# A change to a kernel

A Trainium2 kernel in Tile. Each change is traced through the code before it is run; then its result is given, and at the end why.

## The inputs

From the reference program:

~~~python
D_MODEL = 2048
BATCH = 1
SEQ = 256
DEPTH = 2
HEAD_DIM = 128
ROT_DIM = HEAD_DIM // 4
ROPE_THETA = 500000.0
NORM_EPS = 1e-6
D_FF = 4 * D_MODEL
D_PLE = 256
N_A_LAYERS = DEPTH // 2
N_B_LAYERS = DEPTH - N_A_LAYERS
QBLOCK = 128
NEG_INF = -1e30
FORCE_SCORE = 1e9
TINY = 1e-20
DILATED_GROUPS = ((128, 1), (512, 4), (2048, 16))
HEADS_PER_GROUP_A = D_MODEL // (2 * HEAD_DIM)
NSA_HEADS = D_MODEL // HEAD_DIM
NSA_KV_GROUPS = 4
CMP_LEN = 32
CMP_STRIDE = 16
CMP_HIDDEN = 2 * HEAD_DIM
SLC_LEN = 64
SLC_TOP_N = 16
WIN_LEN = 512
N_NSA_BRANCH = 3
kernel_name = "yoco_dilated_nsa_hybrid"
_drawn_inputs = setup_inputs
def setup_inputs(seed: int = 0) -> dict:
    key = jax.random.key(seed)
    ks = jax.random.split(key, 24)
    f32 = jnp.float32
    def nrm(k, shape, fan_in, scale=1.0):
        return jax.random.normal(k, shape, f32) * (scale * fan_in ** -0.5)
    def gain(k, shape):
        return 1.0 + 0.02 * jax.random.normal(k, shape, f32)
    GA = len(DILATED_GROUPS)
    a_in_cols = 3 * GA * HEADS_PER_GROUP_A * HEAD_DIM
    a_out_rows = HEADS_PER_GROUP_A * HEAD_DIM
    b_q_cols = NSA_HEADS * HEAD_DIM + N_NSA_BRANCH * NSA_HEADS
    kv_cols = 6 * NSA_KV_GROUPS * HEAD_DIM
    return {
        "x": jax.random.normal(ks[0], (BATCH, SEQ, D_MODEL), f32),
        "p": jax.random.normal(ks[1], (DEPTH, BATCH, SEQ, D_PLE), f32),
        "a_w_in": nrm(ks[2], (N_A_LAYERS, D_MODEL, a_in_cols), D_MODEL),
        "a_w_out": nrm(ks[3], (N_A_LAYERS, a_out_rows, D_MODEL), a_out_rows),
        "b_w_qg": nrm(ks[4], (N_B_LAYERS, D_MODEL, b_q_cols), D_MODEL),
        "b_w_out": nrm(ks[5], (N_B_LAYERS, NSA_HEADS * HEAD_DIM, D_MODEL), NSA_HEADS * HEAD_DIM),
        "kv_norm_g": gain(ks[6], (D_MODEL,)),
        "w_kv_shared": nrm(ks[7], (D_MODEL, kv_cols), D_MODEL),
        "cmp_pe_k": 0.1 * jax.random.normal(ks[8], (CMP_LEN, HEAD_DIM), f32),
        "cmp_w1_k": nrm(ks[9], (CMP_LEN * HEAD_DIM, CMP_HIDDEN), CMP_LEN * HEAD_DIM),
        "cmp_w2_k": nrm(ks[10], (CMP_HIDDEN, HEAD_DIM), CMP_HIDDEN, 2.0),
        "cmp_pe_v": 0.1 * jax.random.normal(ks[11], (CMP_LEN, HEAD_DIM), f32),
        "cmp_w1_v": nrm(ks[12], (CMP_LEN * HEAD_DIM, CMP_HIDDEN), CMP_LEN * HEAD_DIM),
        "cmp_w2_v": nrm(ks[13], (CMP_HIDDEN, HEAD_DIM), CMP_HIDDEN, 2.0),
        "attn_norm_g": gain(ks[14], (DEPTH, D_MODEL)),
        "mlp_norm_g": gain(ks[15], (DEPTH, D_MODEL)),
        "mlp_w1": nrm(ks[16], (DEPTH, D_MODEL, D_FF), D_MODEL),
        "mlp_w2": nrm(ks[17], (DEPTH, D_FF, D_MODEL), D_FF, 0.5),
        "ple_norm_g": gain(ks[18], (DEPTH, D_MODEL)),
        "ple_w_gate": nrm(ks[19], (DEPTH, D_MODEL, D_MODEL), D_MODEL),
        "ple_w_proj": nrm(ks[20], (DEPTH, D_PLE, D_MODEL), D_PLE, 0.5),
        "final_norm_g": gain(ks[21], (D_MODEL,)),
    }
def setup_inputs(seed=0):
    import zlib
    import numpy as np
    out = dict(_drawn_inputs(seed))
    spreads = {}
    factors = {'kv_norm_g': 6.148,
     'cmp_pe_k': 4.098,
     'attn_norm_g': 6.448,
     'mlp_norm_g': 3.634,
     'ple_norm_g': 64.0,
     'final_norm_g': 7.596,
     'cmp_pe_v': 8.0}
    for name, (base, spread) in spreads.items():
        noise = np.random.default_rng([zlib.crc32(name.encode()), seed]).standard_normal(out[name].shape)
        drawn = base * np.exp(spread * noise) if base else spread * noise
        out[name] = __import__('jax').numpy.asarray(drawn.astype(out[name].dtype))
    for name, factor in factors.items():
        out[name] = (out[name] * factor).astype(out[name].dtype)
    return out
~~~

## The kernel

This version passes the check below. Parts that the changes do not touch are left out, as marked.

~~~python
import math
from contextlib import ExitStack
import numpy as np
import concourse.bass as bass
import concourse.tile as tile
from concourse import mybir
from concourse._compat import with_exitstack
F32 = mybir.dt.float32
F32R = mybir.dt.float32r
AF = mybir.ActivationFunctionType
ALU = mybir.AluOpType
P = 128
D = 2048
T = 256
KT = D // P
DH = 128
EPS = 1e-6
SCALE = DH ** -0.5
NEG = -1e30
TINY = 1e-20
HA = 8
NGA = 3
HB = 16
GB = 4
NFB = 4
CH = 1024
ROPE_SWAP = [(j + 16) % 32 for j in range(32)]
DMA_AHEAD = 7
SPLIT_AHEAD = 3
RAW_BUFS, HI_BUFS, LO_BUFS = 4, 6, 5
G_ATTN, G_MLP, G_PLE, G_KV, G_FIN = 0, 2, 4, 6, 7
def f32(ap):
    return ap.bitcast(F32)
class Program:
    def __init__(self):
        self.steps, self.active, self.waiting, self.after = [], [], [], []
    def op(self, fn):
        self.steps.append((None, fn))
    def chunk(self, src, fn):
        self.steps.append((src, fn))
    def collect(self, fn):
        kept, self.steps = self.steps, []
        fn()
        got, self.steps = self.steps, kept
        return got
    def advance(self):
        started, self.waiting = self.waiting, []
        going = []
        for g in self.active + started:
            try:
                (self.after if next(g) == "tensor" else going).append(g)
            except StopIteration:
                pass
        self.active = going
    def finish_tensor(self):
        after, self.after = self.after, []
        for g in after:
            self.begin(g)
    def until(self, cond):
        for _ in range(100):
            if cond():
                return
            self.advance()
            self.finish_tensor()
        raise RuntimeError("a step waits for what no earlier step makes")
    def begin(self, g):
        try:
            next(g)
            self.active.append(g)
        except StopIteration:
            pass
    def run(self, load, copy, sub):
        srcs = [s for s, _ in self.steps if s is not None]
        raw, hi, lo = {}, {}, {}
        loaded = at = copied = subbed = 0
        for src, fn in self.steps:
# ... lines 77 to 84 left out
            ahead = max(0, min(SPLIT_AHEAD, at - KT // 2 + 2))
            while loaded < len(srcs) and loaded <= at + DMA_AHEAD:
                if loaded >= RAW_BUFS and loaded - RAW_BUFS >= subbed:
                    break
                raw[loaded] = load(loaded, srcs[loaded])
                loaded += 1
            while copied < loaded and copied <= at + ahead + (ahead > 0):
                hi[copied] = copy(copied, raw[copied])
                copied += 1
            while subbed < copied and subbed <= at + ahead:
                lo[subbed] = sub(subbed, raw.pop(subbed), hi[subbed])
                subbed += 1
            if not starting:
                self.advance()
            self.waiting += fn(hi.pop(at), lo.pop(at)) or []
            self.finish_tensor()
            at += 1
        self.until(lambda: not self.active and not self.waiting)
@with_exitstack
def kernel_body(ctx: ExitStack, tc: tile.TileContext, a: dict, out: bass.AP):
    nc = tc.nc
    ctx.enter_context(tc.manual_schedule())
    prog = Program()
    const = ctx.enter_context(tc.tile_pool(name="const", bufs=1))
    xpool = ctx.enter_context(tc.tile_pool(name="x", bufs=1))
    stat = ctx.enter_context(tc.tile_pool(name="stat", bufs=2))
    tmp = ctx.enter_context(tc.tile_pool(name="tmp", bufs=2))
    xap = ctx.enter_context(tc.tile_pool(name="xa", bufs=KT))
    wpool = ctx.enter_context(tc.tile_pool(name="w", bufs=4))
    pspool = ctx.enter_context(tc.tile_pool(name="ps", bufs=1, space=bass.MemoryType.PSUM))
    cur = {}
    def open_pool(key):
        es = ExitStack()
        cur[key] = es.enter_context(tc.tile_pool(name=key, reuse_waits="tile", bufs=1))
        cur[key + "/es"] = es
    def close_pool(key):
        cur.pop(key)
        cur.pop(key + "/es").close()
    def bank():
        return pspool.tile([P, 512], F32, tag="mm", name="mm", bufs=4)
    def banks2():
        return pspool.tile([P, 2, 512], F32, tag="at", name="at", bufs=2)
    gains = const.tile([P, 8, KT], F32, name="gains")
    nc.scalar.dma_start(gains, a["gains"])
    xp = [xpool.tile([P, 2 * T], F32, name=f"x{j}") for j in range(KT // 2)]
    x = [xp[k // 2][:, k % 2 * T:(k % 2 + 1) * T] for k in range(KT)]
    ones = const.tile([P, P], F32, name="ones")
    nc.vector.memset(ones, 1.0)
    ident = const.tile([P, P], F32, name="ident")
    ropeC = const.tile([32, T], F32, name="ropeC")
    ropeS = const.tile([32, T], F32, name="ropeS")
    pair = const.tile([P, 64], F32, name="pair")
    warm = const.tile([P, 1], F32, name="warm")
    nc.scalar.copy(warm, ones[:, :1])
    def load_x(j, half=None):
        c = slice(0, 2 * T) if half is None else slice(half * T, (half + 1) * T)
        nc.sync.dma_start(xp[j][:, c], a["xT"][:, j * 2 * T:(j + 1) * 2 * T][:, c])
    def load(n, src):
        t = wpool.tile([P, CH], F32, tag="raw", name="raw", bufs=RAW_BUFS)
        for c in pieces(n):
            nc.sync.dma_start(t[:, c], src[:, c])
        if n < KT // 2 - 1:
            load_x(n + 1)
        return t
    def pieces(n):
        return [slice(0, CH // 2), slice(CH // 2, CH)] if n == 0 else [slice(0, CH)]
    def copy(n, t):
        hi = wpool.tile([P, CH], F32R, tag="hi", name="whi", bufs=HI_BUFS)
        for c in pieces(n):
            nc.scalar.copy(hi[:, c], t[:, c])
        return hi
    def sub(n, t, hi):
        lo = wpool.tile([P, CH], F32R, tag="lo", name="wlo", bufs=LO_BUFS)
        for c in pieces(n):
            nc.vector.tensor_sub(lo[:, c], t[:, c], f32(hi)[:, c])
        return lo
    class Norm:
        def __init__(self):
            self.acc, self.n, self.done, self.r = None, 0, 0, None
        def square(self, k, eng=None):
            s = stat.tile([P, T], F32, tag="acc", name="acc") if self.n == 0 else \
                tmp.tile([P, T], F32, tag="sq", name="sq", bufs=3)
            if self.n == 0:
                self.acc = s
            if eng is None:
                nc.scalar.activation(s, x[k], AF.Square)
            else:
                eng.tensor_mul(s, x[k], x[k])
            self.n += 1
            return s
        def add(self, s, eng=None):
            if s is not self.acc:
                (eng or nc.vector).tensor_add(self.acc, self.acc, s)
            self.done += 1
        def column(self, parts):
            ps = banks2()[:, 0, :] if parity[0] else bank()
            for j in range(2):
                for i, p in enumerate(parts):
                    nc.tensor.matmul(ps[:, j:j + 1], p[:, j * P:(j + 1) * P], ones[:, :1],
                                     start=i == 0, stop=i == len(parts) - 1)
            return ps
        def root(self, ps):
            self.v, self.z = (stat.tile([P, 2], F32, tag=n, name=n) for n in ("sv", "sz"))
            nc.vector.tensor_scalar(self.v, ps[:, :2], 1.0 / D, EPS, op0=ALU.mult, op1=ALU.add)
            nc.scalar.activation(self.z, self.v, AF.Sqrt)
        def invert(self):
            v, z = self.v, self.z
            y, r = (stat.tile([P, 2], F32, tag=n, name=n) for n in ("sy", "col"))
            nc.vector.reciprocal(y, z)
            nc.vector.tensor_mul(z, y, y)
            nc.vector.scalar_tensor_tensor(z, z, -0.5, v, op0=ALU.mult, op1=ALU.mult)
            nc.vector.scalar_tensor_tensor(r, z, 1.5, y, op0=ALU.add, op1=ALU.mult)
            self.diag = stat.tile([P, T], F32, tag="diag", name="diag", bufs=1)
            for j in range(2):
                nc.vector.tensor_scalar_mul(self.diag[:, j * P:(j + 1) * P], ident, r[:, j:j + 1])
            self.col = r
        def spread(self, ps):
            nc.tensor.matmul(ps[:, 128:128 + T], ones, self.diag, start=True, stop=True)
            return ps[:, 128:128 + T]
        def factor(self, roped=False):
            while self.done < KT:
                yield
            yield "tensor"
            ps = self.column([self.acc])
            yield
            self.root(ps)
            yield
            self.invert()
            yield "tensor"
            rp = self.spread(ps)
            yield
            r = stat.tile([P, T], F32, tag="sr", name="sr", bufs=1)
            nc.scalar.copy(r, rp)
            if roped:
                yield
                self.rc = stat.tile([P, T], F32, tag="rc", name="rc", bufs=1)
                self.rs = stat.tile([32, T], F32, tag="rs", name="rs", bufs=1)
                nc.vector.tensor_mul(self.rs, r[:32, :], ropeS)
                nc.vector.tensor_copy(self.rc, r)
                nc.vector.tensor_mul(self.rc[:32, :], r[:32, :], ropeC)
            self.r = r
        @property
        def rb(self):
            return self.r
    def split_hi(k, gi):
        t = xap.tile([P, 2 * T], F32R, tag="xa", name="xa")
        nc.scalar.activation(t[:, :T], x[k], AF.Identity, scale=gains[:, gi, k:k + 1])
        return t
    def split_lo(t, k, gi):
        nc.vector.scalar_tensor_tensor(t[:, T:], x[k], gains[:, gi, k:k + 1], f32(t[:, :T]),
                                       op0=ALU.mult, op1=ALU.subtract)
    def split_x(k, gi, to):
        t = split_hi(k, gi)
        yield
        split_lo(t, k, gi)
        to[k] = t
    def renorm(k, gi, to, norm):
        t = split_hi(k, gi)
        s = norm.square(k)
        yield
        split_lo(t, k, gi)
        to[k] = t
        norm.add(s)
    def have(acts, k):
        prog.until(lambda: acts[k] is not None)
        return acts[k]
    def mm_tile(ps, hi, lo, col, rhs, first, last):
        nc.tensor.matmul(ps, hi[:, col:col + P], rhs, start=first, stop=False)
        nc.tensor.matmul(ps[:, :T], lo[:, col:col + P], rhs[:, :T], start=False, stop=last)
    def sum_halves(ps):
        s = tmp.tile([P, T], F32, tag="es", name="es", bufs=4)
        nc.scalar.copy(s, ps[:, :T])
        t = tmp.tile([P, T], F32, tag="et", name="et", bufs=7)
        nc.vector.tensor_add(t, ps[:, T:], s)
        return t
    parity = [0]
    def four_banks():
        parity[0] ^= 1
        if parity[0]:
            return [bank() for _ in range(4)]
        return [p[:, i, :] for p in (banks2(), banks2()) for i in range(2)]
    def delayed(g, n):
        for _ in range(n):
            yield
        yield from g
    def quad(src, nk, acts, done, hooks=None, single_ring=False, late=False):
        st = []
        for c in range(nk // 2):
            def step(hi, lo, c=c):
                if c == 0:
                    st.extend([bank() for _ in range(4)] if single_ring else four_banks())
                for i in range(2):
                    have(acts, 2 * c + i)
                for f in range(4):
                    for i in range(2):
                        k = 2 * c + i
                        mm_tile(st[f], hi, lo, i * 512 + f * P, acts[k], k == 0, k == nk - 1)
                if c < nk // 2 - 1:
                    return []
                return [delayed(done(f, st[f]), f // 2 if late else 0) for f in range(4)]
            prog.chunk(src(c), step)
            for fn in (hooks or {}).get(c, ()):
                prog.op(fn)
    def single(src, acts, done, mid=(), ring=bank, one_half=False):
        st = []
        for c in range(2):
            def step(hi, lo, c=c):
                if c == 0:
                    st.append(ring())
                for i in range(8):
# ... lines 295 to 302 left out
                    mm_tile(st[0], hi, lo, i * P, have(acts, k), k == 0, k == KT - 1)
                return [done(st[0])] if c else []
            prog.chunk(src(c), step)
            if c == 0:
                for fn in mid:
                    prog.op(fn)
    def token_major(src, acts, done, hooks=None, ring=bank):
        st = []
        for c in range(KT // 2):
            def step(hi, lo, c=c):
                if c == 0:
                    if ring is bank:
                        st.extend([bank(), bank()])
                    else:
                        b = banks2()
                        st.extend([b[:, 0, :], b[:, 1, :]])
                for i in range(2):
# ... lines 320 to 322 left out
                    for j in range(2):
# ... lines 324 to 326 left out
                        nc.tensor.matmul(st[j], xh, wl, start=False, stop=k == KT - 1)
                return [done(j, st[j]) for j in range(2)] if c == KT // 2 - 1 else []
            prog.chunk(src(c), step)
            for fn in (hooks or {}).get(c, ()):
                prog.op(fn)
    def to_head(ps, norm, dst, roped, mark, late=0):
        t = sum_halves(ps)
        for _ in range(1 + late):
            yield
        while norm.r is None:
            yield
        if callable(dst):
            dst = dst()
        if not roped:
            nc.vector.tensor_mul(dst, t, norm.rb)
        else:
            sh = tmp.tile([32, T], F32, tag="rsh", name="rsh", bufs=2)
            nc.vector.stream_shuffle(sh, t[:32, :], ROPE_SWAP)
            nc.vector.tensor_mul(dst, t, norm.rc)
            nc.vector.tensor_mul(sh, sh, norm.rs)
            nc.vector.tensor_add(dst[:32, :], dst[:32, :], sh)
        mark()
    def split_to(dst, src):
        nc.scalar.copy(dst[:, :T], src)
        yield
        nc.vector.tensor_sub(dst[:, T:], src, f32(dst[:, :T]))
    def add_to_x(k, ps):
        nc.vector.tensor_add(x[k], ps[:, :T], x[k])
        nc.vector.tensor_add(x[k], ps[:, T:], x[k])
    def new_x():
        return [None] * KT
    def out_proj(src, nk, oT, gi, to, norm, hooks, single_ring):
        for q in range(4):
            def done(f, ps, q=q):
                add_to_x(4 * q + f, ps)
                yield
                yield from renorm(4 * q + f, gi, to, norm)
            quad(lambda c, q=q: src[q * (nk // 2) + c], nk, oT, done, hooks if q == 0 else None,
                 single_ring and q == 0, True)
            if q == 0 and single_ring:
                prog.op(lambda: parity.__setitem__(0, 1))
    def mlp(layer, xg, norm, to, norm2):
        for b in range(NFB):
            h = [None] * 16
            for q in range(4):
                def done(f, ps, q=q, h=h):
                    t = sum_halves(ps)
                    yield
                    while norm.r is None:
                        yield
                    nc.vector.scalar_tensor_tensor(t, t, 0.0, norm.rb, op0=ALU.max, op1=ALU.mult)
                    yield
                    nc.scalar.activation(t, t, AF.Square)
                    ht = cur["h"].tile([P, 2 * T], F32R, tag="h", name="h", bufs=20)
                    yield from split_to(ht, t)
                    h[4 * q + f] = ht
                base = layer * 128 + (b * 4 + q) * 8
                quad(lambda c, base=base: a["w1"][base + c], KT, xg, done,
                     {4: [norm.factor]} if b == 0 and q == 0 else None, late=True)
            for q in range(4):
                def done(f, ps, q=q, b=b):
                    k = 4 * q + f
                    add_to_x(k, ps)
                    if b == NFB - 1:
                        yield
                        yield from renorm(k, G_PLE + layer, to, norm2)
                base = layer * 128 + (b * 4 + q) * 8
                quad(lambda c, base=base: a["w2"][base + c], 16, h, done, late=True)
    def load_p(layer, to):
        for k in range(2):
            s = cur["h"].tile([P, T], F32, tag="ps", name="ps", bufs=2)
            nc.gpsimd.dma_start(s, a["pT"][layer][:, k * T:(k + 1) * T])
            t = cur["h"].tile([P, 2 * T], F32R, tag="pg", name="pg", bufs=2)
            yield
            yield from split_to(t, s)
            to[k] = t
    def ple(layer, pg, xg, norm, nxt, norm2, last):
        pj = [None] * KT
        def last_gate(ps):
            k = KT - 1
            prog.until(lambda: norm2.done == k)
            t = tmp.tile([P, T], F32, tag="et", name="et", bufs=7)
            nc.vector.tensor_mul(t, ps[:, :T], norm.rb)
            nc.scalar.activation(t, t, AF.Sigmoid)
            nc.scalar.activation(warm, ones[:, :1], AF.Sqrt)
            nc.vector.tensor_mul(t, t, pj[k])
            nc.vector.tensor_add(x[k], x[k], t)
            s = norm2.square(k, nc.vector)
            col = norm2.column([norm2.acc, s])
            norm2.root(col)
            nc.scalar.activation(x[k], x[k], AF.Identity, scale=gains[:, G_FIN, k:k + 1])
            norm2.invert()
            r = norm2.spread(col)
            for i, (k0, n) in enumerate([(0, 1), (1, 1)] + [(2 * j, 2) for j in range(1, KT // 2)]):
                y = xp[k0 // 2][:, k0 % 2 * T:(k0 % 2 + n) * T]
                y3 = y.rearrange("p (n t) -> p n t", t=T)
                nc.vector.tensor_mul(y3, y3, r[:, None, :].to_broadcast([P, n, T]))
                (nc.sync, nc.scalar)[i % 2].dma_start(out[:, k0 * T:(k0 + n) * T], y)
            return
            yield
        def gate_done(k, ps):
            t = sum_halves(ps)
            for _ in range(k % 4 // 2):
                yield
            while norm.r is None:
                yield
            nc.vector.tensor_mul(t, t, norm.rb)
            yield
            nc.scalar.activation(t, t, AF.Sigmoid)
            yield
            nc.vector.tensor_mul(t, t, pj[k])
            nc.vector.tensor_add(x[k], x[k], t)
            yield
            if last or k < 12:
                s = norm2.square(k)
                if last:
                    nc.scalar.activation(x[k], x[k], AF.Identity, scale=gains[:, G_FIN, k:k + 1])
                yield
                norm2.add(s)
            else:
                yield from renorm(k, G_KV, nxt, norm2)
        for q in range(4):
            def proj_done(f, ps, q=q):
                s = tmp.tile([P, T], F32, tag="es", name="es", bufs=4)
                nc.scalar.copy(s, ps[:, :T])
                t = cur["h"].tile([P, T], F32, tag="pj", name="pj", bufs=8)
                nc.vector.tensor_add(t, ps[:, T:], s)
                pj[4 * q + f] = t
                return
                yield
            quad(lambda c, q=q: a["w_proj"][layer * 4 + q], 2, pg, proj_done)
            hooks = {4: [norm.factor]} if q == 0 else {}
            if q == 3 and not last:
                for c in range(6):
                    hooks[c] = [lambda k=k: split_x(k, G_KV, nxt) for k in (2 * c, 2 * c + 1)]
            if q == 3 and last:
                for f in range(4):
                    single(lambda c, f=f: a["w_gl"][2 * f + c], xg,
                           (lambda ps, k=12 + f: gate_done(k, ps)) if f < 3 else last_gate,
                           ring=lambda: banks2()[:, 0, :], one_half=f == 3)
            else:
                quad(lambda c, q=q: a["w_gate"][layer * 32 + q * 8 + c], KT, xg,
                     lambda f, ps, q=q: gate_done(4 * q + f, ps), hooks)
    n_a0, n_m0, n_p0, n_b1, n_m1, n_p1, n_fin = (Norm() for _ in range(7))
    x_a0, x_m0, x_p0, x_kv, x_a1, x_m1, x_p1 = (new_x() for _ in range(7))
    def start0():
        load_x(0, 0)
        load_x(0, 1)
        open_pool("A")
        pa = cur["A"]
        cur["mA0"] = pa.tile([P, NGA * P], F32, name="mA0")
        cur["mA1"] = pa.tile([P, NGA * T], F32, name="mA1")
    def tables():
        nc.sync.dma_start(ident, a["ident"])
        nc.sync.dma_start(ropeC, a["ropeC"])
        nc.sync.dma_start(ropeS, a["ropeS"])
        nc.sync.dma_start(cur["mA0"], a["mA0"])
        nc.sync.dma_start(cur["mA1"], a["mA1"])
    prog.op(start0)
    def start_x(k):
        return split_x(k, G_ATTN, x_a0)
    prog.op(lambda: start_x(0))
    prog.op(lambda: start_x(1))
    def square_pair(j):
        pa = cur["A"]
        if j == 0:
            cur["sum2"] = pa.tile([P, NGA * (P + T)], F32, name="p", tag="p")[:, :2 * T]
        total = cur["sum2"]
        s = pa.tile([P, 2 * T], F32, tag="v1", name="v1", bufs=3) if j else total
        nc.scalar.activation(s, xp[j], AF.Square)
        yield
        if j:
            nc.vector.tensor_add(total, total, s)
        if j == KT // 2 - 1:
            n_a0.acc = stat.tile([P, T], F32, tag="acc", name="acc")
            nc.vector.tensor_add(n_a0.acc, total[:, :T], total[:, T:])
            n_a0.done = KT
    qk, va, ready = {}, {}, {}
    oT = [None] * HA
    def qk_done(h, i, ps):
        if i == 0:
            qk[h] = cur["A"].tile([P, 6 * T], F32, tag="qk", name="qk", bufs=2)
            ready[h] = 0
        def mark():
            ready[h] += 1
        yield from to_head(ps, n_a0, qk[h][:, i * T:(i + 1) * T], True, mark)
    def v_done(u, j, ps):
        while n_a0.r is None:
            yield
        v = cur["A"].tile([P, 512], F32, tag="v1", name="v1", bufs=3) if j else \
            cur["A"].tile([P, 2, 512], F32R, tag="v0", name="v0", bufs=3)
        col = n_a0.col[:, j:j + 1]
        nc.scalar.activation(v if j else v[:, 0], ps, AF.Identity, scale=col)
        if not j:
            yield
            nc.vector.scalar_tensor_tensor(v[:, 1], ps, col, f32(v[:, 0]), op0=ALU.mult, op1=ALU.subtract)
        va[u, j] = v
    sm = {}
    def a_scores(h):
        prog.until(lambda: ready.get(h) == 6)
        sb = banks2()
        flat, s0 = sb.rearrange("p a b -> p (a b)"), bank()
        for g in range(NGA):
            q, k = qk[h][:, g * T:(g + 1) * T], qk[h][:, (3 + g) * T:(4 + g) * T]
            nc.tensor.matmul(s0[:, g * P:(g + 1) * P], q[:, :P], k[:, :P], start=True, stop=True)
            nc.tensor.matmul(flat[:, g * T:(g + 1) * T], q[:, P:], k, start=True, stop=True)
        yield
        pa = cur["A"]
        p = pa.tile([P, NGA * (P + T)], F32, tag="p", name="p")
        s4 = pa.tile([P, 4], F32, tag="s4", name="s4", bufs=2)
        lo, parts = 0, []
        for j, (src, mask) in enumerate(((s0, cur["mA0"]), (flat, cur["mA1"]))):
            w = mask.shape[1]
            parts.append(p[:, lo:lo + w])
            nc.vector.tensor_tensor_reduce(out=parts[j], in0=src[:, :w], in1=mask, scale=-SCALE, scalar=3e38,
                                           op0=ALU.add, op1=ALU.min, accum_out=s4[:, j:j + 1])
            lo += w
        yield
        for j, d in enumerate(parts):
            nc.scalar.activation(d, d, AF.Exp, bias=s4[:, j:j + 1], scale=-1.0, accum_out=s4[:, 2 + j:3 + j])
        yield
        nc.vector.reciprocal(s4[:, 2:4], s4[:, 2:4])
        for j, d in enumerate(parts):
            nc.vector.tensor_scalar_mul(d, d, s4[:, 2 + j:3 + j])
        sm[h] = p
    def a_transpose(h):
        prog.until(lambda: h in sm)
        p = sm.pop(h)
        sb = banks2()
        flat, t0 = sb.rearrange("p a b -> p (a b)"), bank()
        w = NGA * P
        for g in range(NGA):
# ... lines 559 to 563 left out
        pt = cur["A"].tile([P, NGA, 2, T], F32R, tag="pt", name="pt", bufs=2)
        pl = cur["A"].tile([P, w], F32, tag="pl", name="pl", bufs=2)
        early = flat[:, :NGA * T].rearrange("p (g t) -> p g t", g=NGA)
        nc.scalar.copy(pt[:, :, 0, :], early)
        nc.scalar.copy(pl, t0[:, :w])
        yield
        nc.vector.tensor_sub(pt[:, :, 1, :], early, f32(pt[:, :, 0, :]))
        sm[h, "T"] = pt, pl
    def a_pv(h, wide=False):
        units = {divmod(3 * h + g, 4)[0] for g in range(NGA)}
        prog.until(lambda: (h, "T") in sm and all((u, j) in va for u in units for j in range(2)))
        pt, pl = sm.pop((h, "T"))
        pv = (banks2()[:, 0, :] if wide else bank())[:, :T]
        for g in range(NGA):
            u, c = divmod(3 * h + g, 4)
# ... lines 579 to 581 left out
            for vp, pp in ((0, 0), (0, 1), (1, 0)):
                nc.tensor.matmul(pv, va[u, 0][:, vp, c], pt[:, g, pp, :], start=g == vp == pp == 0,
                                 stop=g == NGA - 1 and vp == 1)
            if g == 0:
                nc.tensor.matmul(pv[:, P:], va[u, 1][:, c], pl[:, :P], start=False, stop=False)
        yield
        o = cur["A"].tile([P, 2 * T], F32R, tag="oT", name="oT", bufs=HA)
        yield from split_to(o, pv)
        oT[h] = o
    def v_unit(u, hooks=None, ring=bank):
        token_major(lambda c: a["w_v"][u * 8 + c], x_a0, lambda j, ps: v_done(u, j, ps), hooks, ring)
    hooks = {c: [lambda k=k: start_x(k) for k in (2 * c + 2, 2 * c + 3)] for c in range(7)}
    hooks[4].append(tables)
    v_unit(0, hooks, banks2)
    prog.op(lambda: nc.vector.tensor_add(pair, ident[:, :64], ident[:, 64:]) and None)
    for h in range(HA):
        for i in range(6):
            single(lambda c, h=h, i=i: a["w_qk"][(h * 6 + i) * 2 + c], x_a0,
                   lambda ps, h=h, i=i: qk_done(h, i, ps),
                   [lambda h=h: a_scores(h - 1)] if h and i == 1 else
                   [lambda h=h: a_transpose(h - 1)] if h and i == 3 else
                   [lambda i=i: square_pair(2 * i)] if not h and i < 4 else ())
            if not h and i < 4:
                prog.op(lambda i=i: square_pair(2 * i + 1))
            if not h and i == 3:
                prog.op(lambda: n_a0.factor(True))
            if 0 < h < HA - 1 and i == 4:
                prog.op(lambda h=h: a_pv(h - 1))
        u = (1, 2, None, 3, 4, None, None, 5)[h]
# ... lines 611 to 615 left out
    out_proj(a["w_oA"], HA, oT, G_MLP, x_m0, n_m0,
             {0: [lambda: a_pv(HA - 2, True)], 1: [lambda: a_pv(HA - 1, True)]}, True)
    prog.op(lambda: close_pool("A"))
    prog.op(lambda: open_pool("h"))
# ... lines 620 to 624 left out
    def start1():
        while x_kv[KT - 1] is None or n_b1.r is None:
            yield
        close_pool("h")
# ... lines 629 to 634 left out
        kvt["vc"] = pb.tile([P, GB * DH], F32R, name="vc")
        nc.gpsimd.memset(f32(kvt["vc"]), 0.0)
        kvt["m0"] = pb.tile([P, P], F32, name="m0")
        kvt["m1"] = pb.tile([P, T], F32, name="m1")
        kvt["mc"] = pb.tile([P, 2, 2, 16], F32, name="mc")
        nc.gpsimd.dma_start(kvt["m0"], a["mB0"])
        nc.gpsimd.dma_start(kvt["m1"], a["mB1"])
        nc.gpsimd.dma_start(kvt["mc"], a["mC"])
        kvt["gs"] = pb.tile([P, 2, 64], F32, name="gs")
        for j in range(2):
            kvt["pc", j] = pb.tile([P, P], F32R, name=f"pc{j}")
            kvt["pcT", j] = pb.tile([P, T], F32R, name=f"pcT{j}")
            for n in ("pc", "pcT"):
                nc.gpsimd.memset(f32(kvt[n, j]), 0.0)
        for n in ("w2_k", "w2_v"):
            zt[n] = pb.tile([P, 2, DH], F32, name=n)
            nc.gpsimd.dma_start(zt[n], a[n])
        for n in ("rcC", "rcS"):
            zt[n] = pb.tile([64, 32], F32, name=n)
            nc.gpsimd.dma_start(zt[n], a[n])
        open_pool("C")
        pc = cur["C"]
        for n in ("rk", "rv"):
            zt[n] = pc.tile([P, GB * T], F32, name=n)
        for j in range(2):
            zt["z", j] = pc.tile([P, 8, 2, GB, 16], F32R, name=f"z{j}")
            nc.gpsimd.memset(f32(zt["z", j]), 0.0)
        for n in ("pe_k", "pe_v"):
            zt[n] = pc.tile([P, 32], F32, name=n)
            nc.gpsimd.dma_start(zt[n], a[n])
    KW = 16 + 2 * T
    def k_or_o():
        return cur["O"].tile([P, 2 * KW], F32R, tag="ko", name="ko", bufs=HB // 2)
    def kt(g, part):
        return kvt["k", g][:, part * KW:(part + 1) * KW]
    def kt_blocks(g, part, i):
        return kt(g, part)[:, 16:].rearrange("p (j n t) -> p j n t", j=2, n=2)[:, :, i, :]
    def raw_quad(n, i, hooks=None):
        def done(f, ps):
            def mark():
                ready[n] = ready.get(n, 0) + 1
            yield from to_head(ps, n_b1, lambda: zt[n][:, f * T:(f + 1) * T], False, mark, f)
        quad(lambda c: a["w_kv"][i * 8 + c], KT, x_kv, done, hooks)
    def key_quad(n, i, which, hooks=None):
        def done(f, ps):
            t = tmp.tile([P, T], F32, tag="et", name="et", bufs=7)
            yield from to_head(ps, n_b1, t, True, lambda: None, 2 * f)
            t2 = t.rearrange("p (j t) -> p j t", j=2)
            yield
            nc.scalar.copy(kt_blocks(f, 0, which), t2)
            yield
            nc.vector.tensor_sub(kt_blocks(f, 1, which), t2, f32(kt_blocks(f, 0, which)))
            ready[n] = ready.get(n, 0) + 1
        quad(lambda c: a["w_kv"][i * 8 + c], KT, x_kv, done, hooks)
    def value_unit(n, i, hooks=None):
        def done(j, ps):
            col = n_b1.col[:, j:j + 1]
            if (n, 0) not in kvt:
                value_tiles(n, cur["S"])
            if j:
                nc.scalar.activation(kvt[n, 1], ps, AF.Identity, scale=col)
            else:
                v = kvt[n, 0]
                nc.scalar.activation(v[:, 0], ps, AF.Identity, scale=col)
                yield
                nc.vector.scalar_tensor_tensor(v[:, 1], ps, col, f32(v[:, 0]), op0=ALU.mult, op1=ALU.subtract)
            ready[n, j] = True
        token_major(lambda c: a["w_kv"][i * 8 + c], x_kv, done, hooks, banks2)
    def z_group(n, b):
        prog.until(lambda: ready.get("r" + n) == GB)
        raw, pe, z = zt["r" + n], zt["pe_" + n], zt["z", b % 2]
        zf = cur["C"].tile([P, GB, 15, 8], F32, tag="zf", name="zf", bufs=2)
# ... lines 707 to 713 left out
        for g in range(GB):
            nc.scalar.copy(h4[:, g], zf[:, g])
        yield
        for g in range(GB):
            nc.vector.tensor_sub(l4[:, g], zf[:, g], f32(h4[:, g]))
        ready["z", n, b] = True
    def compress(n, ring, then):
        st = []
        for c in range(8):
            def step(hi, lo, c=c):
                b = c // 2
                prog.until(lambda: ("z", n, b) in ready)
                z = zt["z", b % 2]
                if c == 0:
                    st.append(ring()[:, :256])
                for i in range(4):
                    zl = z[:, 4 * (c % 2) + i].rearrange("p a g n -> p (a g n)")
                    cols = slice(i * 256, (i + 1) * 256)
                    nc.tensor.matmul(st[0], zl, hi[:, cols], start=c == 0 and i == 0, stop=False)
                    nc.tensor.matmul(st[0], zl, lo[:, cols], start=False, stop=c == 7 and i == 3)
                return [gelu(n, st[0])] if c == 7 else []
            prog.chunk(a["w_c1"][(0 if n == "k" else 8) + c], step)
# ... lines 736 to 739 left out
    def gelu(n, ps):
        s = tmp.tile([P, T], F32, tag="et", name="et", bufs=7)
        nc.scalar.copy(s, ps)
        yield
        yield "tensor"
        y = bank()[:64, :256]
        nc.tensor.matmul(y, pair, s, start=True, stop=True)
        yield
        t = tmp.tile([64, T], F32, tag="et", name="et", bufs=7)
        u = tmp.tile([64, T], F32, tag="et", name="et", bufs=7)
        nc.scalar.activation(t, y, AF.Square)
        yield
        nc.vector.tensor_scalar(t, t, 0.044715, 1.0, op0=ALU.mult, op1=ALU.add)
        nc.vector.tensor_mul(t, y, t)
        yield
        nc.scalar.activation(t, t, AF.Tanh, scale=math.sqrt(2.0 / math.pi))
        yield
        nc.vector.scalar_tensor_tensor(u, t, 1.0, y, op0=ALU.add, op1=ALU.mult)
        yield
        yield "tensor"
        ps = bank()
        for k in range(2):
            nc.tensor.transpose(ps[:, k * 64:(k + 1) * 64], u[:, k * P:(k + 1) * P], ident[:64, :64])
        yield
        if n == "k":
            uT = cur["B"].tile([P, P], F32, name="uT", tag="uT", bufs=1)
            nc.scalar.copy(uT, ps[:, :P])
        else:
            uT = cur["B"].tile([P, 8, 3, 16], F32, name="uT3")
            nc.scalar.copy(uT, ps[:, :P].rearrange("p (b n) -> p b n", n=16)[:, :, None, :]
                           .to_broadcast([P, 8, 3, 16]))
        yield
        yield "tensor"
        yield from (comp_k(uT) if n == "k" else comp_v(uT))
    def comp_k(uT):
        ps = bank()
        for k in range(2):
            nc.tensor.matmul(ps[:64, :DH], uT[:, k * 64:(k + 1) * 64], zt["w2_k"][:, k, :],
                             start=k == 0, stop=k == 1)
        yield
        kc = cur["B"].tile([64, DH], F32, name="kc")
        nc.scalar.mul(kc, ps[:64, :DH], 0.5)
        yield
        w = cur["B"].tile([64, 32], F32, name="kcr")
# ... lines 784 to 788 left out
        yield "tensor"
        ps = bank()
        nc.tensor.transpose(ps[:, :64], kc, ident[:64, :64])
        yield
        for g in range(GB):
            nc.scalar.copy(kt(g, 0)[:, :16], ps[:, 16 * g:16 * g + 16])
        yield
        for g in range(GB):
            nc.vector.tensor_sub(kt(g, 1)[:, :16], ps[:, 16 * g:16 * g + 16], f32(kt(g, 0)[:, :16]))
        ready["kc"] = True
    def comp_v(uT):
        ps = bank()
        for g in range(GB):
            for k in range(2):
                nc.tensor.matmul(ps[:48, g * DH:(g + 1) * DH], uT[:, 4 * k + g].rearrange("p a n -> p (a n)"),
                                 zt["w2_v"][:, k, :], start=k == 0, stop=k == 1)
        yield
        v = kvt["vc"]
        nc.scalar.mul(v[:48], ps[:48, :], 0.5)
        yield
        nc.vector.scalar_tensor_tensor(v[32:48], ps[32:48, :], 0.5, f32(v[32:48]), op0=ALU.mult, op1=ALU.subtract)
        ready["vc"] = True
    def zipped(one, two):
        for i in range(max(len(one), len(two))):
            prog.steps += one[i] if i < len(one) else []
            prog.steps += two[i] if i < len(two) else []
    def by_chunk(steps):
        out = []
        for s in steps:
            if s[0] is not None:
                out.append([])
            out[-1].append(s)
        return out
    def both(f, g):
        zipped(by_chunk(prog.collect(f)), by_chunk(prog.collect(g)))
    key_quad("ks", 2, 0, {4: [lambda: n_b1.factor(True)], 7: [start1]})
    key_quad("kw", 4, 1)
    raw_quad("rk", 0)
    raw_quad("rv", 1, {5: [lambda: z_group("k", 0)], 6: [lambda: z_group("k", 1)]})
    both(lambda: compress("k", bank, "v"), lambda: value_unit("vs", 3))
    both(lambda: compress("v", bank, None),
         lambda: value_unit("vw", 5, {c: [lambda k=k: split_x(k, G_ATTN + 1, x_a1) for k in (2 * c, 2 * c + 1)]
                                      for c in range(8)}))
    def value_tiles(n, pool):
        kvt[n, 0] = pool.tile([P, 2, GB * DH], F32R, name=n + "0")
        kvt[n, 1] = pool.tile([P, GB * DH], F32, name=n + "1")
    def start_heads():
        close_pool("C")
        open_pool("S")
    prog.op(start_heads)
    def pt_tile():
        return cur["S"].tile([P, 6 * T], F32R, tag="pt", name="pt", bufs=1)
    def q_tile():
        return cur["S"].tile([P, 2 * T], F32R, tag="qT", name="qT", bufs=1)
    def gates(hi, lo):
        def go():
            hi3, lo3 = (f32(t).rearrange("p (k c) -> p k c", c=64) for t in (hi, lo))
            w = []
            for t in (pt_tile(), q_tile()):
                t4 = t.rearrange("p (k a c) -> p k a c", a=2, c=64)
                k0 = len(w)
                w += [t[:, k * P:(k + 1) * P] for k in range(t4.shape[1])]
                nc.scalar.copy(t4[:, :, 0, :], hi3[:, k0:len(w)])
                nc.vector.tensor_copy(t4[:, :, 1, :], lo3[:, k0:len(w)])
            yield
            yield "tensor"
            ps = bank()
            for k in range(KT):
                nc.tensor.matmul(ps, w[k], have(x_a1, k),
# ... lines 858 to 861 left out
            yield "tensor"
            ps = bank()
            for j in range(2):
                nc.tensor.matmul(ps[:, j * 64:(j + 1) * 64], t[:, j * P:(j + 1) * P], pair, start=True, stop=True)
            yield
            for j in range(2):
# ... lines 868 to 870 left out
            for j in range(2):
                g = kvt["gs"][:, j, :HB]
                nc.vector.tensor_scalar_mul(g, g, kvt["mc"][:, 1, j, 0:1])
            ready["gs"] = True
        return [go()]
    prog.chunk(a["w_g"], gates)
    qT = {}
    def q_done(h, ps):
        t = sum_halves(ps)
        sh = tmp.tile([32, T], F32, tag="rsh", name="rsh", bufs=2)
        nc.vector.stream_shuffle(sh, t[:32, :], ROPE_SWAP)
        nc.vector.tensor_mul(t, t, n_b1.rc)
        nc.vector.tensor_mul(sh, sh, n_b1.rs)
        nc.vector.tensor_add(t[:32, :], t[:32, :], sh)
        yield
        d = q_tile()
        nc.scalar.copy(d[:, :T], t)
        nc.vector.tensor_sub(d[:, T:], t, f32(d[:, :T]))
        qT[h] = d
    def b_scores(h, ring=bank):
        prog.until(lambda: h in qT and "kc" in ready)
        g = h // 4
        q = qT.pop(h)
        first = ring()
        if ring is not bank:
            first = first[:, 0, :]
        sc = banks2().rearrange("p a b -> p (a b)")
        n0 = 16 + T
        lo0 = 512 - n0
        for qp, kp, go, end in ((0, 0, True, False), (1, 0, False, False), (0, 1, False, True)):
            q0, q1 = (q[:, qp * T + j * P:qp * T + (j + 1) * P] for j in range(2))
            nc.tensor.matmul(first[:, :n0], q0, kt(g, kp)[:, :n0], start=go, stop=end)
# ... lines 903 to 905 left out
        ps = cur["S"]
        p = ps.tile([P, 3 * T], F32, tag="p", name="p", bufs=2)
        nm = ps.tile([P, 6], F32, tag="nm", name="nm", bufs=3)
        sums = ps.tile([P, 3, 2], F32, tag="sums", name="sums", bufs=3)
        ce = ps.tile([P, 32], F32, tag="ce", name="ce", bufs=3)
        pc = kvt["pc", h % 2].rearrange("p (j a n) -> p j a n", j=2, n=16)
        two = lambda t: t.rearrange("p (j t) -> p j t", j=2)
        late = sc[:, lo0 + 16:lo0 + 16 + 2 * T].rearrange("p (j n t) -> p j n t", j=2, n=2)
        parts = ((0, ce[:, :16], first[:, :16], kvt["mc"][:, 0, 0, :]),
                 (1, ce[:, 16:], sc[:, lo0:lo0 + 16], kvt["mc"][:, 0, 1, :]),
                 (2, p[:, :P], first[:, 16:16 + P], kvt["m0"]),
                 (4, p[:, P:T], first[:, 16 + P:n0], kvt["m0"]),
                 (3, two(p[:, T:2 * T]), late[:, :, 0, :], two(kvt["m1"])),
                 (5, two(p[:, 2 * T:]), late[:, :, 1, :], two(kvt["m1"])))
        for i, dst, src, mask in parts:
            nc.vector.tensor_tensor_reduce(out=dst, in0=src, in1=mask, scale=-SCALE, scalar=3e38,
                                           op0=ALU.add, op1=ALU.min, accum_out=nm[:, i:i + 1])
        yield
        sums2 = sums.rearrange("p b j -> p (b j)")
# ... lines 925 to 927 left out
        yield
        while "gs" not in ready:
            yield
        nc.vector.tensor_scalar_max(sums2, sums2, TINY)
# ... lines 932 to 942 left out
    def b_transpose(h):
# ... lines 944 to 952 left out
        pl = cur["S"].tile([P, T], F32, tag="pl", name="pl", bufs=1)
# ... lines 954 to 987 left out
    hooks = {0: [lambda: b_pv(HB - 4, True), lambda: b_transpose(HB - 3)],
             1: [lambda: b_scores(HB - 1, banks2)],
             2: [lambda: b_pv(HB - 3, True), lambda: b_transpose(HB - 2)],
             4: [lambda: b_pv(HB - 2, True), lambda: b_transpose(HB - 1)],
             5: [lambda: b_pv(HB - 1, True)]}
# ... lines 993 to 1001 left out
def _quads(w):
    k, n = w.shape
    return w.reshape(k // 256, 2, P, n // 512, 512).transpose(3, 0, 2, 1, 4).reshape(-1, P, CH)
def _singles(w):
    n = w.shape[1] // P
    return w.reshape(2, 8, P, n, P).transpose(3, 0, 2, 1, 4).reshape(-1, P, CH)
def _feature_major(v):
    k = v.shape[1]
    return v.T.reshape(k // P, P, -1).transpose(1, 0, 2).reshape(P, -1)
def _tables():
# ... lines 1012 to 1014 left out
    def cs(pos):
        ang = pos.astype(f)[:, None] * inv[None, :]
        c, s = np.cos(ang).astype(f), np.sin(ang).astype(f)
        return np.concatenate([c, c], 1), np.concatenate([-s, s], 1)
# ... lines 1019 to 1021 left out
    c, s = cs(np.tile(cmp_pos, GB))
# ... lines 1023 to 1025 left out
    add = [np.where(v, 0.0, NEG).astype(f) for v in valid]
# ... lines 1027 to 1063 left out
def kernel(**inputs):
# ... lines 1065 to 1071 left out
    args = {n: nc.dram_tensor(f"in_{n}", v.shape, _mybir.dt.from_np(v.dtype), kind="ExternalInput").ap()
            for n, v in laid.items()}
    out = nc.dram_tensor("out_0", (P, KT * T), F32, kind="ExternalOutput").ap()
# ... lines 1075 to 1080 left out
~~~

## The check

Each version is built for the chip and then run in the instruction-level simulator with its race detector on. The run must end, and the outputs must be finite and agree with the reference within bounds. A version can fail by a data race, a semaphore race, a deadlock, NaN or inf, wrong values, a read of memory that it has not written, or a refusal by the build. The simulator fills memory that was never written with NaN and refuses most reads of bytes that still belong to an earlier tile. Tile gives a tile its slot at its first write; tiles of one tag take their slots in the order in which the code first writes them, while other ready work may be reordered; a deadlock over slots is found when the kernel is built. The race detector takes semaphore waits and drains, with what follows from them, as order. Queue order serves between TensorE's matmuls and transposes, except in the row-tile case below; on another engine it does not order a compute instruction's write after an earlier compute instruction's read, whatever the distance. It also counts as data races, when nothing orders them, two engines on one PSUM bank and 32-partition quadrant, reads included; two matmuls from different row tiles of one tiling mode into one bank and quadrant; and two Pool instructions in which different Q7 cores both read or both write the same 16 partitions, the cores being counted from each operand's start partition. A wait on an engine's compute instruction covers its earlier compute instructions. Most reads of SBUF or PSUM bytes last written under another tensor's name are refused, padding included.

## Change 1, to the kernel above

~~~diff
--- before.py
+++ after.py
@@ -130,6 +130,8 @@
     x = [xp[k // 2][:, k % 2 * T:(k % 2 + 1) * T] for k in range(KT)]
     ones = const.tile([P, P], F32, name="ones")
     nc.vector.memset(ones, 1.0)
+    onesr = const.tile([P, P], F32R, name="onesr")
+    nc.gpsimd.memset(f32(onesr), 1.0)
     ident = const.tile([P, P], F32, name="ident")
     ropeC = const.tile([32, T], F32, name="ropeC")
     ropeS = const.tile([32, T], F32, name="ropeS")
@@ -201,6 +203,28 @@
         def spread(self, ps):
             nc.tensor.matmul(ps[:, 128:128 + T], ones, self.diag, start=True, stop=True)
             return ps[:, 128:128 + T]
+        def factor_rows(self):
+            while self.done < KT:
+                yield
+            a = stat.tile([P, 2 * T], F32R, tag="sum2", name="sum2", bufs=1)
+            nc.scalar.copy(a[:, :T], self.acc)
+            yield
+            nc.vector.tensor_sub(a[:, T:], self.acc, f32(a[:, :T]))
+            yield "tensor"
+            ps = banks2()[:, 0, :] if parity[0] else bank()
+            nc.tensor.matmul(ps, onesr, a, start=True, stop=True)
+            yield
+            v, z = (stat.tile([P, T], F32, tag=n, name=n, bufs=1) for n in ("wv", "wz"))
+            r = stat.tile([P, T], F32, tag="sr", name="sr", bufs=1)
+            nc.vector.tensor_scalar(z, ps[:, :T], 1.0 / D, EPS, op0=ALU.mult, op1=ALU.add)
+            nc.vector.scalar_tensor_tensor(v, ps[:, T:], 1.0 / D, z, op0=ALU.mult, op1=ALU.add)
+            nc.scalar.activation(z, v, AF.Sqrt)
+            yield
+            nc.vector.reciprocal(r, z)
+            nc.vector.tensor_mul(z, r, r)
+            nc.vector.scalar_tensor_tensor(z, z, -0.5, v, op0=ALU.mult, op1=ALU.mult)
+            nc.vector.scalar_tensor_tensor(r, z, 1.5, r, op0=ALU.add, op1=ALU.mult)
+            self.r = r
         def factor(self, roped=False):
             while self.done < KT:
                 yield
@@ -382,7 +406,7 @@
                     h[4 * q + f] = ht
                 base = layer * 128 + (b * 4 + q) * 8
                 quad(lambda c, base=base: a["w1"][base + c], KT, xg, done,
-                     {4: [norm.factor]} if b == 0 and q == 0 else None, late=True)
+                     {4: [norm.factor_rows]} if b == 0 and q == 0 else None, late=True)
             for q in range(4):
                 def done(f, ps, q=q, b=b):
                     k = 4 * q + f
@@ -455,7 +479,7 @@
                 return
                 yield
             quad(lambda c, q=q: a["w_proj"][layer * 4 + q], 2, pg, proj_done)
-            hooks = {4: [norm.factor]} if q == 0 else {}
+            hooks = {4: [norm.factor_rows]} if q == 0 else {}
             if q == 3 and not last:
                 for c in range(6):
                     hooks[c] = [lambda k=k: split_x(k, G_KV, nxt) for k in (2 * c, 2 * c + 1)]
~~~

### Trace

1. The hunks, in order.
 - Hunk 1 adds `onesr`, [128,128] F32R in `const` (bufs=1), filled by `nc.gpsimd.memset(f32(onesr), 1.0)`.
 - Hunk 2 adds `factor_rows`. It uses new tags in `stat`: "sum2" [P,2T] F32R, "wv" and "wz" [P,T] F32, each with bufs=1. It reuses "sr" [P,T] bufs=1, one PSUM tile from ring "at" or "mm", and one matmul over 512 columns.
 - Hunk 3 makes the `mlp` hook at c=4 call `norm.factor_rows`.
 - Hunk 4 makes the `ple` hook at c=4 call `norm.factor_rows`.

2. Is the memset of `onesr` legal, and who writes the bytes first? Pool writes SBUF, all 128 partitions, under the tile's own name, once, at the start. The same form fills `kvt["vc"]`, whose rows 48 to 127 have no other printed writer. The value 1.0 is exact in any rounding. The only reader is the matmul in `factor_rows`, which Tile orders by semaphore. Nothing wrong here.

3. Arithmetic of `factor_rows`. `acc` is [128,256], the sum over k of squares. `a[:, :T]` is its rounded value and `a[:, T:]` the remainder. `matmul(ps, onesr, a)` gives in every partition m, column t, the sum over p: columns 0..255 the high part, 256..511 the low part. Then z = hi/D + EPS and v = lo/D + z, so v is the full mean square plus EPS. sqrt gives z and r = 1/z. z becomes r², then −0.5·r²·v, and r becomes (z + 1.5)·r. That is the same Newton step as `invert`, already spread over tokens. The values are right.

4. Operand rules. The output is 512 fp32 columns, one 2 KiB bank, which the Trainium skill gives as the limit of one matmul. Each VectorE instruction that reads PSUM has one PSUM input: `ps[:, :T]` in the first, and `ps[:, T:]` with `z` from SBUF in the second. ScalarE reads only SBUF there. Both matmul operands are F32R, as in `mm_tile`. All legal.

5. Does a user of these norms need `col`, `diag`, `rc` or `rs`? `.col` is read for `n_a0` in `v_done` and for `n_b1` in `value_unit`. `.rc` and `.rs` are read in `to_head` with those two norms and in `q_done`. Both keep `factor(True)`. `mlp` and `gate_done` read `norm.r` and `norm.rb` only, and `last_gate` makes its own column for `norm2`. The removed calls take nothing with them.

6. Slots and order of PSUM. Take `mlp` b=0, q=0.
 - The `done` of the preceding quad runs `add_to_x` at c=0, `renorm`'s first half at c=1 and its second at c=2. f=2 and f=3 follow one chunk later, so `done` reaches 16 by c=3.
 - The hook follows c=4. With a start at the c=5 advance, the copy is at 5, the subtraction at 6, the matmul after the step of c=6, and the PSUM readers at the c=7 advance. The last four vector operations come at the next advance.
 - `parity[0]` has not flipped at c=6, so `ps` lies in the ring the current quad does not use. Its readers are issued before the next quad's c=0 takes that ring.
 - If the hook starts one advance later, the readers are still issued before that step, since `advance()` precedes `fn`.
 - The hook's handling lies partly in the left-out lines of `run`. On the printed ones no slot cycle appears.

7. "sr" has bufs=1 and is shared with `factor`. Each norm's `r` is last read by its own section's `done` functions before the next norm writes, with four or more quads in between. In `factor_rows` the first write of `r` is the reciprocal, and it is read only afterwards. "wv" and "wz" are written before being read. Closed.

8. Space. Growth per partition is 512 (`onesr`) + 2048 (sum2) + 1024 (wv) + 1024 (wz) = 4608 bytes. Does it fit? Base pools before the change, in bytes:
 - const: gains 512, ones 512, ident 512, ropeC 1024, ropeS 1024, pair 256, warm 32 (padded): 3872.
 - x: 8 × 2048 = 16384.
 - stat: acc 2048; sv, sz, sy, col 2 × 32 each = 256; diag, sr, rc, rs 4096: 6400.
 - tmp: sq 3, es 4, et 7, rsh 2, of 1024 each: 16384.
 - xa: 16 × 2048 = 32768.
 - w: (4 + 6 + 5) × 4096 = 61440.
 The sum is 137248 before and 141856 after.

9. Pool "A" is open above these: mA0 1536, mA1 3072, p 4608, v1 3 × 2048 = 6144, v0 3 × 4096 = 12288, qk 2 × 6144 = 12288, s4 64, pt 2 × 6144 = 12288, pl 2 × 1536 = 3072, oT 8 × 2048 = 16384. The sum is 71744. Total before: 208992. Total after: 213600. The Trainium skill gives about 208 KiB usable per partition, 224 KiB less 16 KiB of DMA scratch, which is 212992. The old version fits with 4000 bytes left; the new one is 608 over.

10. Could that escape because sum2, wv and wz are first written after `close_pool("A")`? `stat` stays open for the whole kernel, so its space stands beside every later pool as well. Phase "h" is 40960 + 2048 + 4096 + 8192 = 55296, total 197152, which fits. The heads phase of layer B is the second test, from printed tiles:
 - "O": ko 8 × 4224 = 33792.
 - "B": vc 2048, m0 512, m1 1024, mc 256, gs 512, pc and pcT 3072, w2 2048, rcC and rcS 256, uT 512, uT3 1536, kc 512, kcr 128: 12416.
 - "S": pt 6144, qT 2048, p 6144, nm 96, sums 96, ce 384, pl 1024: 15936.
 - Value tiles vs and vw: 2 × 6144 = 12288; the pool of vs is in left-out lines, but the tiles are needed by the heads.
 This sums to 74432. Before: 211680, 1312 bytes under 212992. After: 216288, 3296 over. By this stage the three stat tags have been written, so late first writes do not help.

11. Does the diff give any space back? No line removes a tag: diag, sv, sz, sy and col remain in use through `factor` and `last_gate`, and no `bufs` falls. Both the A phase and the heads phase therefore exceed the limit, while the old totals sit just below it.

12. Weighing. The arithmetic, PSUM rings, operand rules and tile order all close. The one fault is space: 4608 bytes are added where 4000 and 1312 were free. It is met at build, before any run, on every schedule. The remaining doubt is the exact usable limit, which the Trainium skill gives only as about 208 KiB. The forecast is that the build will refuse the kernel for lack of SBUF.

Verdict before the run: the build refuses it (chance of passing: 9 in 100).

### Result

The version was refused by the build.

~~~text
ValueError: Not enough space for pool "A" with 70.0625 kb per partition, max_allocated=0 in MemoryType.SB. There was 69.3125 kb per partition left
  Pool allocated at kernel.py:118
  line 1100, in kernel: kernel_body(tc, args, out)
~~~

## Trying a fix

Step 9 found this fault: its 71744 bytes for pool "A" are the message's 70.0625 kb, against 69.3125 kb left, so 768 bytes are missing. Step 10 names a further phase. A repair must return all 4608 bytes; pool "h" and a shared `ones` do.

~~~diff
--- before.py
+++ after.py
@@ -129,8 +129,7 @@
     xp = [xpool.tile([P, 2 * T], F32, name=f"x{j}") for j in range(KT // 2)]
     x = [xp[k // 2][:, k % 2 * T:(k % 2 + 1) * T] for k in range(KT)]
-    ones = const.tile([P, P], F32, name="ones")
+    onesr = const.tile([P, P], F32R, name="onesr")
+    ones = f32(onesr)
     nc.vector.memset(ones, 1.0)
-    onesr = const.tile([P, P], F32R, name="onesr")
-    nc.gpsimd.memset(f32(onesr), 1.0)
     ident = const.tile([P, P], F32, name="ident")
     ropeC = const.tile([32, T], F32, name="ropeC")
@@ -207,5 +206,5 @@
             while self.done < KT:
                 yield
-            a = stat.tile([P, 2 * T], F32R, tag="sum2", name="sum2", bufs=1)
+            a = cur["h"].tile([P, 2 * T], F32R, tag="sum2", name="sum2", bufs=1)
             nc.scalar.copy(a[:, :T], self.acc)
             yield
@@ -215,5 +214,5 @@
             nc.tensor.matmul(ps, onesr, a, start=True, stop=True)
             yield
-            v, z = (stat.tile([P, T], F32, tag=n, name=n, bufs=1) for n in ("wv", "wz"))
+            v, z = (cur["h"].tile([P, T], F32, tag=n, name=n, bufs=1) for n in ("wv", "wz"))
             r = stat.tile([P, T], F32, tag="sr", name="sr", bufs=1)
             nc.vector.tensor_scalar(z, ps[:, :T], 1.0 / D, EPS, op0=ALU.mult, op1=ALU.add)
~~~

The pools `const` and `stat` return to their old sizes, so pool "A" and the heads phase fit as before. Pool "h" grows from 55296 to 59392 bytes beside 137248, a total of 196640. Both views of `ones` hold exact 1.0. The main risk is whether pool "h" is already open at the `mlp` hook of layer 1, whose opening is likely in left-out lines. A schedule fault hidden by the build refusal is a smaller risk. Chance of passing: 84 in 100.

The patched version passed the check.

The run confirms that with these bytes moved every pool fits and that pool "h" is open at both `mlp` hooks, a guess at left-out lines for layer 1; the patched version was not run on a chip. The patch cures the fault for the check and gives up only the separate `onesr` fill on Pool. "must return all 4608 bytes" is false: "A" lacked 768, and the heads phase would lack 3456 by step 10's sum against the limit that the message implies.

## Why change 1 failed

A pool must fit in the bytes that the open pools leave, and a tag keeps its space for as long as its pool stays open, written or not. The message shows the rule; the Trainium skill gives the limit as about 208 KiB per partition. `factor_rows` first runs after `close_pool("A")`, yet its `stat` tags are reserved beside "A". Before the change, 3840 spare bytes protected these lines.

On a chip. The build refuses this version, so no program exists and nothing reaches a chip.

The trace in hindsight. Step 9 decided it. Its margins are off by 160 bytes: "4000 bytes left" is 3840 and "608 over" is 768. With the base of 141856 the message implies 212832 usable, not 212992; whether the limit or a tile in left-out lines accounts for the 160 is not shown. Step 12 repeats "4000 and 1312"; on the same correction these are 3840 and 1152.

Step 10's second overflow, in the heads phase, rests partly on left-out lines and was not reached by the failing build. On the corrected figure it would be 3456 over. The patched version does not have it, since `const` and `stat` are back at their old sizes. Step 12's doubt about the exact limit is settled for pool "A".

Step 7's "four or more quads in between" is false for `n_b1`: the `gate_done` calls of the last `ple` quad of layer 0 read `norm.rb`, and `n_b1.factor(True)` is hooked at c=4 of the `key_quad` whose `x_kv` they fill. The order that step 7 needs still holds there, because `factor` waits for `done` to reach 16, and each `gate_done` calls `norm2.add` only after it has read `norm.rb`.

To carry over. When a change adds tags to a pool that stays open for the whole kernel, add their padded bytes times `bufs` to every phase's pools, even phases in which the new tiles are never written.
